# A change to a kernel

A Trainium2 kernel in raw Bass. Each change is traced through the code before it is run; then its result is given, and at the end why.

## The inputs

From the reference program:

~~~python
D_MODEL = 2048
BATCH = 1
SEQ = 128
DEPTH = 2
DEC_BATCH = 1
DEC_SEQ = 128
PAST_LEN = 128
GRID_W = 64
HEAD_DIM = 128
N_HEADS_A = D_MODEL // (2 * HEAD_DIM)
N_HEADS_B = D_MODEL // (2 * HEAD_DIM)
N_KV_B = max(1, N_HEADS_B // 4)
G_B = N_HEADS_B // N_KV_B
NA_ROWS = 8
NA_COLS = 16
WIN_B = 128
BLK = 128
D_RNN = D_MODEL
N_RG_BLOCKS = 16
RG_BLOCK = D_RNN // N_RG_BLOCKS
CONV_W = 4
CONV_PAD_L = 2
RG_C = 8.0
D_FF = 4 * D_MODEL
ROPE_BASE = 10000.0
EPS = 1e-6
NEG = -1e30
N_ATT_LAYERS = (DEPTH + 1) // 2
N_REC_LAYERS = DEPTH // 2
QA_W = N_HEADS_A * HEAD_DIM
QB_W = N_HEADS_B * HEAD_DIM
KVB_W = N_KV_B * HEAD_DIM
D_ATT_IN = 3 * QA_W + QB_W + 2 * KVB_W
D_ATT_OUT = QA_W + QB_W
kernel_name = "hybrid_diffusion_na_swa_rglru_step"
~~~

The reference program's inputs, by name, type and shape:

~~~text
x_prompt: float32 [1, 128, 2048]
x_sample: float32 [1, 128, 2048]
c: float32 [1, 2048]
cache_a_k: float32 [1, 1, 128, 8, 128]
cache_a_v: float32 [1, 1, 128, 8, 128]
cache_b_k: float32 [1, 1, 128, 2, 128]
cache_b_v: float32 [1, 1, 128, 2, 128]
state_rg_fwd: float32 [1, 1, 2048]
state_rg_bwd: float32 [1, 1, 2048]
c_ctx: float32 [2048]
w_ada: float32 [2, 2048, 12288]
b_ada: float32 [2, 12288]
g_pre_mix: float32 [2, 2048]
g_post_mix: float32 [2, 2048]
g_pre_ffn: float32 [2, 2048]
g_post_ffn: float32 [2, 2048]
w_att_in: float32 [1, 2048, 4608]
w_att_out: float32 [1, 2048, 2048]
sink_b: float32 [1, 2, 4]
rpb_a: float32 [1, 8, 15, 31]
w_rec_in: float32 [1, 2048, 4096]
conv_w: float32 [1, 4, 2048]
conv_b: float32 [1, 2048]
w_rg_a: float32 [1, 2, 16, 128, 128]
b_rg_a: float32 [1, 2, 2048]
w_rg_x: float32 [1, 2, 16, 128, 128]
b_rg_x: float32 [1, 2, 2048]
rg_lambda: float32 [1, 2, 2048]
w_rec_out: float32 [1, 2048, 2048]
w_ff1: float32 [2, 2048, 8192]
w_ff2: float32 [2, 8192, 2048]
~~~

## The kernel

This version passes the check below. Parts that the changes do not touch are left out, as marked.

~~~python
import concourse.bass as bass
from concourse import mybir
from contextlib import ExitStack
D = 2048
T = 128
NG = 2
P = 128
KC = D // P
FF = 4 * D
HD = 128
NA = 8
NKV = 2
QKV_W = 3 * NA * HD + NA * HD + 2 * NKV * HD
QA0, KA0, VA0, QB0, KB0, VB0 = 0, 1024, 2048, 3072, 4096, 4352
GRID_W = 64
RPB_ROWS, RPB_COLS = 15, 31
EPS = 1e-6
SCALE = float(HD) ** -0.5
BLK = 512
QKV_BLOCKS = QKV_W // BLK
TILE = 4
NRAW = 4
NSPLIT = 4
GELU_C = 0.7978845608028654
class Sweep:
    def __init__(self, name, n, mode, weight, col0, tiles, blocks, ada, ada_at, order, out, skew=True):
        self.name, self.n, self.mode = name, n, mode
        self.weight, self.col0 = weight, col0
        self.tiles, self.blocks = tiles, blocks
        self.ada, self.ada_at = ada, ada_at
        self.order = order
        self.out = out
        self.skew = skew
        self.halves = 2 * order.count("M")
        assert order.count("M") == tiles * blocks and len(order) % NRAW == 0
# ... lines 36 to 64 left out
def hybrid_step(nc, A, out):
    fp32 = mybir.dt.float32
    fp32r = mybir.dt.float32r
    ALU = mybir.AluOpType
    ACT = mybir.ActivationFunctionType
    AX = mybir.AxisListType.X
    def tiles_of(w):
        return w.rearrange("(t c p) n -> t p c n", c=TILE, p=P)
    W = {
# ... lines 74 to 79 left out
    S = {s.name: s for s in plan(W)}
# ... lines 81 to 84 left out
    with ctx:
        def sb(name, shape, dt=fp32):
            return ctx.enter_context(nc.sbuf_tensor(name, shape, dt))
        def sem(name):
            return ctx.enter_context(nc.semaphore(name))
        raw = sb("raw", [P, NRAW, TILE, BLK])
        w_hi = sb("w_hi", [P, NSPLIT, 2, BLK], fp32r)
        w_lo = sb("w_lo", [P, NSPLIT, 2, BLK], fp32r)
        xt = sb("xt", [P, KC, 2 * NG * T], fp32r)
        x = sb("x", [P, NG, D])
        gate = sb("gate", [P, NG, D])
        R = sb("R", [P, 16384])
        cond = sb("cond", [P, KC, 32])
        ada_rows = sb("ada_rows", [P, BLK])
        bias_rows = sb("bias_rows", [P, BLK])
        gain_rows = sb("gain_rows", [P, BLK])
        ada_cols = sb("ada_cols", [P, 2, KC, NG])
        ident = sb("ident", [P, P])
        flip = sb("flip", [P, P])
        sel = sb("sel", [P, 2])
        vec_a = sb("vec_a", [P, 96])
        vec_r = sb("vec_r", [P, 13 * KC])
        window = sb("window", [P, T])
        rope_cos = sb("rope_cos", [P, 64])
        rope_sin = sb("rope_sin", [P, 64])
        rpb = sb("rpb", [P, 4, T])
        th_a = rpb[:, :, :].rearrange("p (d h) t -> p d (h t)", d=2)
        small = sb("small", [P, 128])
        lam_exp2 = sb("lam_exp2", [P, 2 * KC])
        hidden = R[:, :].rearrange("p (c t) -> p c t", t=NG * T)
        qkv = R[:, 0:NG * QKV_W].rearrange("p (g n) -> p g n", g=NG)
        o = NG * QKV_W
        ctx_k = R[:, o:o + 1280].rearrange("p (h d) -> p h d", d=HD)
        ctx_v = R[:, o + 1280:o + 2560].rearrange("p (h d) -> p h d", d=HD)
        o += 2560
        q_t = R[:, o:o + 1024].rearrange("p (g h t) -> p g h t", g=NG, h=4)
        k_t = R[:, o + 1024:o + 2048].rearrange("p (g h t) -> p g h t", g=NG, h=4)
        ck_t = R[:, o + 2048:o + 2560].rearrange("p (h t) -> p h t", h=4)
# ... lines 123 to 137 left out
        junk = R[:, 4096:8192].rearrange("p (a n) -> p a n", a=4)
        stage = R[:, 2048:2048 + 3 * P].rearrange("p (a k) -> p a k", a=3)
        lam_t = R[:, 3072:3072 + 6 * 2 * KC].rearrange("p (a k) -> p a k", a=6)
        silu_t = R[:, 3584:3584 + 2 * NG * KC].rearrange("p (a k) -> p a k", a=2)
        ssq = small[:, 0:8].rearrange("p (g b) -> p g b", g=NG)
        ssq_x = small[:, 8:12].rearrange("p (g b) -> p g b", g=NG)
        mean = small[:, 12:14]
        rstd = small[:, 14:16]
        half_neg = small[:, 16:18]
        gs = small[:, 32:64].rearrange("p (c g) -> p c g", g=NG)
        mx = small[:, 64:72].rearrange("p (g h) -> p g h", g=NG)
        den = small[:, 72:80].rearrange("p (g h) -> p g h", g=NG)
        sink = small[:, 80:88]
        sink_e = small[:, 88:96].rearrange("p (g h) -> p g h", g=NG)
        states = small[:, 96:96 + 2 * KC]
        state_rows = rpb[0:2 * KC, 0, :]
        CONV_W, CONV_B, B_A, B_X, LAM, H0 = 0, 64, 80, 112, 144, 176
        ps = [ctx.enter_context(nc.psum_tensor(f"bank{i}", [P, BLK], fp32)) for i in range(8)]
        raw_landed = [sem(f"raw_landed{i}") for i in range(NRAW)]
        hi_ready = sem("hi_ready")
        lo_ready = sem("lo_ready")
        half_used = sem("half_used")
        ada_used = sem("ada_used")
        g0_done = sem("g0_done")
        chunk_done = sem("chunk_done")
        out_read_act = sem("out_read_act")
        out_read_dve = sem("out_read_dve")
        lo_copied = sem("lo_copied")
        chunk_read = sem("chunk_read")
        hidden_ready = sem("hidden_ready")
        bias_landed = sem("bias_landed")
        gain_landed = sem("gain_landed")
        ada_row = sem("ada_row")
        ada_small = sem("ada_small")
        ada_fin = sem("ada_fin")
        x_landed = sem("x_landed")
        id_landed = sem("id_landed")
        const_landed = sem("const_landed")
        vec_a_landed = sem("vec_a_landed")
        vec_r_landed = sem("vec_r_landed")
        cache_landed = sem("cache_landed")
        rpb_landed = sem("rpb_landed")
        rg_landed = [sem("rg_landed0"), sem("rg_landed1")]
        stored = sem("stored")
        cleared = sem("cleared")
        dve_step = sem("dve_step")
        vec_turned = sem("vec_turned")
        vec_ready = sem("vec_ready")
        cond_tanh = sem("cond_tanh")
        cond_ready = sem("cond_ready")
        lam_abs = sem("lam_abs")
        lam_exp = sem("lam_exp")
        rg_ready = sem("rg_ready")
        x_ready = sem("x_ready")
        ssq_ready = sem("ssq_ready")
        mean_ready = sem("mean_ready")
        rstd_ready = sem("rstd_ready")
        diag_ready = sem("diag_ready")
# ... lines 196 to 234 left out
        def first(it):
            return isinstance(it, int) and it == 0
        RG_GATES_AT, RG_TANHS_AT, RG_DRIVE_AT, RG_SCAN_AT = (0, 2, 3, 5), (2, 3, 5, 7), (3, 4, 6, 7), (0, 1, 3, 5)
        NORM_BANKS = (6, 7, 5)
        PROB_BANKS = ((0, 1, 2), (0, 1, 2), (0, 1, 2), (5, 6, 7))
        NORM_BEFORE = ("att_in_a", "ff1_0", "rec_in_a", "ff1_1")
        NORM_ADA = {0: 8, 1: 20, 2: 28, 3: 44}
        def heads_of(i):
            if i < 2:
                return True, QA0 + i * BLK, KA0 + i * BLK, VA0 + i * BLK, 4 * i, 4
            return False, QB0 + (i - 2) * BLK, KB0 + (i - 2) * HD, VB0 + (i - 2) * HD, NA + i - 2, 1
        def stream(s, it, p):
            return p % NRAW, 16 * (s.pos0 // NRAW + it * (len(s.order) // NRAW) + p // NRAW + 1)
# ... lines 248 to 262 left out
        def iterations(eng, s, body, before):
            body(s, 0, before)
            if s.n == 2:
                body(s, 1, (s, 0))
            elif s.n > 2:
                with eng.Fori(1, s.n) as it:
                    body(s, it, (s, it - 1))
            return s, s.n - 1
        class Steps:
            def __init__(self, eng, sem):
                self.eng, self.sem, self.n, self.ahead = eng, sem, 0, 0
            def __call__(self, ins):
                self.n += 1
                ins.then_inc(self.sem, 1)
                self.eng.wait_ge(self.sem, self.n + self.ahead)
        @block.sync
        def _(sp):
            def tiles(s, it, before):
                m = a = 0
                for p, kind in enumerate(s.order):
# ... lines 283 to 293 left out
                    if free:
                        sp.wait_ge(*free)
                    sp.dma_start(raw[:, p % NRAW, :, :], w[:, :, bass.ds(col, BLK)]).then_inc(raw_landed[p % NRAW], 16)
            sp.dma_start(stage[0:96, 0, :], A["vectors"][0:96, :]).then_inc(vec_a_landed, 16)
            sp.dma_start(ident[:, :], A["ident"]).then_inc(id_landed, 16)
            sp.dma_start(sel[:, :], A["sel"]).then_inc(id_landed, 16)
            for s in sweeps:
                iterations(sp, s, tiles, None)
        @block.gpsimd
        def _(pool):
            def ada_loads(s, it, before):
                b = s.ada0 + it
                layer, col = s.ada_at
                if not isinstance(b, int) or b > 0:
                    pool.wait_ge(ada_row, b)
                src = A["b_ada"][layer:layer + 1, bass.ds((col + it) * BLK, BLK)]
                pool.dma_start(bias_rows[0:NG, :], src.broadcast_to([NG, BLK])).then_inc(bias_landed, 16)
                if s.ada == "gate":
                    name = "g_post_ffn" if col >= 20 else "g_post_mix"
                    pool.wait_ge(ada_fin, b)
                    src = A[name][layer:layer + 1, bass.ds(it * BLK, BLK)]
                    pool.dma_start(gain_rows[:, :], src.broadcast_to([P, BLK])).then_inc(gain_landed, 16)
            def rsqrt(n):
                pool.wait_ge(mean_ready, n)
                nc.gpsimd.tensor_tensor(rstd, mean, half_neg, ALU.pow).then_inc(rstd_ready, 1)
            pool.wait_ge(cleared, 1)
# ... lines 320 to 324 left out
            pool.dma_start(window[:, :], A["window"]).then_inc(const_landed, 16)
            pool.dma_start(rope_cos[:, :], A["rope_cos"]).then_inc(const_landed, 16)
            pool.dma_start(rope_sin[:, :], A["rope_sin"]).then_inc(const_landed, 16)
            pool.dma_start(sink, A["sink_b"].rearrange("a k g -> a (k g)").broadcast_to([P, 8])).then_inc(const_landed, 16)
            def load_rpb(quad):
                for r in range(2):
                    for rk in range(2):
                        at = 4 * quad * RPB_ROWS * RPB_COLS + (rk - r + 7) * RPB_COLS - 48
                        src = bass.AP(tensor=A["rpb_a"].tensor, offset=at,
                                      ap=[[1, GRID_W], [RPB_ROWS * RPB_COLS, 4], [1, GRID_W]])
                        pool.dma_start(rpb[GRID_W * r:GRID_W * (r + 1), :, GRID_W * rk:GRID_W * (rk + 1)], src)\
                            .then_inc(rpb_landed, 16)
# ... lines 337 to 361 left out
            def rg_loads(s, it, before):
                for j in range(4):
                    if not (first(it) and j < 2):
                        pool.wait_ge(gates_done, 4 * it + j - 1)
                    for k, name in enumerate(("w_rg_a", "w_rg_x")):
                        src = A[name][0, :, bass.ds(4 * it + j, 1), :, :].rearrange("d o k j -> k d (o j)")
                        pool.dma_start(w_rg[:, j % 2, 2 * k:2 * k + 2, :], src).then_inc(rg_landed[j % 2], 16)
                ada_loads(s, it, before)
            pool.wait_ge(xt_ready, 3 * KC // 2)
# ... lines 371 to 386 left out
        def _(pe):
            def ada_tile(s, it, p, a):
                slot, landed = stream(s, it, p)
                b = s.ada0 + it
                pe.wait_ge(raw_landed[slot], landed)
                if a == 0 and not (isinstance(b, int) and b == 0):
                    pe.wait_ge(ada_row, b)
                for j in range(TILE):
                    mm = nc.tensor.matmul(ps[4][32 * j:32 * j + 32, :], cond[:, TILE * a + j, :],
                                          raw[:, slot, j, :], start=(a == 0), stop=(a == TILE - 1))
                mm.then_inc(ada_used, 1)
            def ada_end(s, it):
                b = s.ada0 + it
                pe.wait_ge(ada_row, b + 1)
                if not (isinstance(b, int) and b == 0):
                    pe.wait_ge(ada_fin, b)
                if s.name == "rec_in_a" and isinstance(it, int) and it == s.n - 1:
                    pe.wait_ge(gates_read, 4)
                if s.ada == "cols":
                    for m in range(BLK // P):
                        mm = nc.tensor.matmul(ps[5][:, NG * m:NG * m + NG], ada_rows[:, m * P:(m + 1) * P],
                                              sel[:, :], start=True, stop=True)
                else:
                    for g in range(NG):
                        mm = nc.tensor.matmul(ps[5 + g][:, :], sel[:, g:g + 1].broadcast_to([P, P]),
                                              ada_rows[:, :], start=True, stop=True)
                mm.then_inc(ada_small, 1)
            def token_half(s, h, g, hh, begin, end):
                for k in range(2):
                    c = (2 * hh + k) % KC
                    hi = xt[:, c, g * T:(g + 1) * T]
                    lo = xt[:, c, (NG + g) * T:(NG + g + 1) * T]
                    o = ps[g][:, :]
                    nc.tensor.matmul(o, hi, w_hi[:, h, k, :], start=(begin and k == 0), stop=False)
                    nc.tensor.matmul(o, hi, w_lo[:, h, k, :], start=False, stop=False)
                    mm = nc.tensor.matmul(o, lo, w_hi[:, h, k, :], start=False, stop=(end and k == 1))
                return mm
            def feature_half(s, h, m, hh, begin, end):
                for k in range(2):
                    c = (2 * hh + k) % KC
                    nc.tensor.matmul(ps[m][:, :], w_hi[:, h, k, m * P:(m + 1) * P], xt[:, c, :],
                                     start=(begin and k == 0), stop=False)
                    mm = nc.tensor.matmul(ps[m][:, 0:NG * T], w_lo[:, h, k, m * P:(m + 1) * P],
                                          xt[:, c, 0:NG * T], start=False, stop=(end and k == 1))
                return mm
            def rg_gates(it, j):
# ... lines 433 to 439 left out
                for k in range(4):
                    at = (k % 2) * NG * T
                    mm = nc.tensor.matmul(ps[6 + k // 2][:, at:at + NG * T], w_rg[:, j % 2, k, :],
                                          xc[:, bass.ds(n, 1), :, :].rearrange("p o g t -> p (o g) t"), start=True, stop=True)
                mm.then_inc(gates_done, 1)
            def body(s, it, before):
                lanes = NG if s.mode == "token" else BLK // P
                m = a = 0
                for p, kind in enumerate(s.order):
# ... lines 449 to 456 left out
                    for q in range(2):
# ... lines 458 to 472 left out
                        for lane in range(lanes):
# ... lines 474 to 477 left out
                            else:
                                mm = feature_half(s, h % NSPLIT, lane, hh, hh == 0, False)
                        mm.then_inc(half_used, 1)
                    if t == s.tiles - 1:
                        for lane in range(lanes):
# ... lines 483 to 512 left out
            def turn_normed(n, j0, j1):
                pe.wait_ge(diag_ready, n + 1)
                for j in range(j0, j1):
                    if j == 2:
                        pe.wait_ge(ada_fin, NORM_ADA[n])
                    if j >= 3:
                        pe.wait_ge(mod_ready, n * KC // 2 + j - 2)
                    for c in range(2):
                        for g in range(NG):
                            at = (c * NG + g) * T
                            mm = nc.tensor.matmul(ps[NORM_BANKS[j % 3]][:, at:at + T], x[:, g, (2 * j + c) * P:(2 * j + c + 1) * P],
                                                  diag[:, g, :], start=True, stop=True)
                    mm.then_inc(turned, 1)
            def att_turn(i):
                near, q0, k0, _, h0, nk = heads_of(i)
# ... lines 528 to 539 left out
                for j in range(nk):
# ... lines 541 to 543 left out
                    mm = nc.tensor.transpose(ps[4][:, j * T:(j + 1) * T], ctx_k[:, h0 + j, :], ident[:, :])
                mm.then_inc(qk_turned, 1)
            def att_scores(i):
                near = heads_of(i)[0]
                pe.wait_ge(qk_copied_act, i + 1)
                pe.wait_ge(qk_copied_dve, i + 1)
                for j in range(4):
                    kj = j if near else 0
                    for bank, g, keys in ((5, 0, k_t[:, 0, kj, :]), (6, 1, k_t[:, 1, kj, :]), (7, 1, ck_t[:, kj, :])):
                        mm = nc.tensor.matmul(ps[bank][:, j * T:(j + 1) * T], q_t[:, g, j, :], keys, start=True, stop=True)
                if near:
                    pe.wait_ge(rpb_landed, 16 * 4 * (i + 1))
                    mm = nc.tensor.matmul(ps[4][:, :], flip[:, :], rpb[:, :, :], start=True, stop=True)
                mm.then_inc(scores_done, 1)
            def att_values(i):
                _, q0, _, v0, h0, nk = heads_of(i)
                own_p, own_s, context = (ps[b] for b in PROB_BANKS[i])
                pe.wait_ge(probs_ready, i + 1)
                for j in range(4):
                    nc.tensor.transpose(own_p[:, j * T:(j + 1) * T], prob_p[:, j, :], ident[:, :])
                    nc.tensor.transpose(own_s[:, j * T:(j + 1) * T], prob_s[:, j, 0:T], ident[:, :])
                    mm = nc.tensor.transpose(context[:, j * T:(j + 1) * T], prob_s[:, j, T:2 * T], ident[:, :])
                mm.then_inc(probs_turned, 1)
                pe.wait_ge(probs_copied_act, i + 1)
                pe.wait_ge(probs_copied_dve, i + 1)
                for j in range(nk):
# ... lines 570 to 575 left out
                    mm = nc.tensor.matmul(ps[2][:, cols], ctx_v[:, h0 + j, :],
                                          pc_t[:, j * (4 // nk):(j + 1) * (4 // nk), :], start=False, stop=True)
                mm.then_inc(pv_done, 1)
            for s in sweeps:
                s.xt_ready = None
# ... lines 581 to 585 left out
            S["ff1_1"].xt_ready = (xt_ready, 3 * KC // 2, 1)
            pe.wait_ge(vec_a_landed, 16)
            pe.wait_ge(id_landed, 32)
            nc.tensor.transpose(ps[5][:, 0:96], stage[0:96, 0, :], ident[0:96, 0:96]).then_inc(vec_turned, 1)
            pe.wait_ge(vec_r_landed, 32)
            nc.tensor.transpose(ps[6][:, 0:112], stage[0:112, 1, :], ident[0:112, 0:112])
            nc.tensor.transpose(ps[6][:, 112:208], stage[0:96, 2, :], ident[0:96, 0:96]).then_inc(vec_turned, 1)
            pe.wait_ge(vec_ready, 2)
            pe.wait_ge(cond_ready, 1)
            last = iterations(pe, S["ada0"], body, None)
            ada_end(*last)
            turn_normed(0, 0, 3)
            last = iterations(pe, S["att_in_a"], body, None)
            last = iterations(pe, S["att_in_b"], body, last)
            ada_end(*last)
            att_turn(0)
            att_scores(0)
            for i in range(3):
                att_turn(i + 1)
# ... lines 605 to 616 left out
            pe.wait_ge(scanned, KC)
            nc.tensor.matmul(ps[6][0:2 * KC, 0:P], states, ident[:, :], start=True, stop=True).then_inc(states_turned, 1)
            ada_end(*last)
            pe.wait_ge(state_rows_ready, 1)
# ... lines 621 to 624 left out
        def _(act):
# ... lines 626 to 642 left out
            def split_early(name, h0, h1):
                for h in range(h0, h1):
                    split(S[name], 0, h)
            def out_ready(s, blk, g):
                if g == 0:
                    act.wait_ge(g0_done, s.token0 + blk + 1)
                else:
                    act.wait_ge(half_used, s.half0 + (blk + 1) * 2 * s.tiles)
            def token_out(s, blk, g):
                out_ready(s, blk, g)
                if s.out == "qkv":
                    nc.scalar.activation(qkv[:, g, bass.ds((s.col0 + blk) * BLK, BLK)], ps[g][:, :], ACT.Copy)\
                        .then_inc(out_read_act, 1)
                else:
                    act.wait_ge(out_read_act, NG * (s.token0 + blk) + g)
                    nc.scalar.activation(ps[7][:, :], ps[g][:, :], ACT.Square,
                                         accum_out=ssq[:, g, bass.ds(s.col0 + blk, 1)]).then_inc(out_read_act, 1)
            def feature_out(s, blk, m):
                if m < 3:
                    act.wait_ge(chunk_done, 3 * (s.feature0 + blk) + m + 1)
                else:
                    act.wait_ge(half_used, s.half0 + (blk + 1) * 2 * s.tiles)
                dst = hidden[:, bass.ds(4 * (s.col0 + blk) + m, 1), :]
                if s.out == "xr":
                    dst = gel[:, m:m + 1, :]
                    if m == 0 and not first(blk):
                        act.wait_ge(conv_ready, 4 * blk)
                nc.scalar.activation(dst, ps[m][:, NG * T:2 * NG * T].rearrange("p (o t) -> p o t", o=1), ACT.Copy)\
                    .then_inc(lo_copied, 1)
            def rg_tanhs(it, j):
                n = 4 * it + j
                steps.n, steps.ahead = 0, n * 2
                act.wait_ge(gates_done, n + 1)
                if not first(it):
                    act.wait_ge(scanned, n - 3)
                for d in range(2):
                    cols = [vec_r[:, bass.ds(base + d * KC + n, 1)] for base in (B_A, LAM, B_X)]
                    fast = lam_exp2[:, bass.ds(d * KC + n, 1)]
                    steps(nc.scalar.activation(th_a[:, d, :], ps[6][:, d * NG * T:(d + 1) * NG * T],
                                               ACT.Tanh, scale=0.5, bias=cols[0]))
                    nc.scalar.activation(root[:, j, d, :], th_a[:, d, :], ACT.Tanh, scale=cols[1], bias=cols[1])
                    nc.scalar.activation(decay[:, j, d, :], th_a[:, d, :], ACT.Exp, scale=fast, bias=fast)
                    e = nc.scalar.activation(drive[:, j, d, :], ps[7][:, d * NG * T:(d + 1) * NG * T],
                                             ACT.Tanh, scale=0.5, bias=cols[2])
                e.then_inc(gates_read, 1)
            def rg_roots(it):
                act.wait_ge(gates_read, 4 * it + 4)
                flat = root.rearrange("p c d n -> p (c d n)")
                nc.scalar.activation(flat, flat, ACT.Sqrt).then_inc(roots_ready, 1)
            def gelu_squares(blk):
                act.wait_ge(chunk_read, 4 * (S["rec_in_b"].feature0 + blk) + 4)
                if first(blk):
                    act.wait_ge(conv_ready, KC)
                else:
                    act.wait_ge(y_ready, blk)
                nc.scalar.activation(gel, gr[:, bass.ds(4 * blk, 4), :], ACT.Square,
                                     scale=(0.044715 * GELU_C) ** 0.5).then_inc(gelu_square, 1)
            def gelu_tanhs(blk):
                act.wait_ge(gelu_arg, blk + 1)
                nc.scalar.activation(gel, gel, ACT.Tanh).then_inc(gelu_tanh, 1)
# ... lines 703 to 724 left out
            def flush(last):
                s, it = last
                blk = it * s.blocks + s.blocks - 1
                if s.mode == "token":
                    for g in range(NG):
                        token_out(s, blk, g)
                else:
                    for m in range(4):
                        feature_out(s, blk, m)
            def squares_of_x(n):
                for k in range(4):
                    g, c = divmod(k, 2)
                    if n == 0:
                        act.wait_ge(x_landed, 32)
                    else:
                        act.wait_ge(x_ready, 4 * (n - 1) + k + 1)
                    nc.scalar.activation(junk[:, k, :], x[:, g, c * 1024:(c + 1) * 1024], ACT.Square,
                                         accum_out=ssq_x[:, g, c:c + 1]).then_inc(ssq_ready, 1)
            def norm(n, ahead, h0):
                for j in range(KC // 2):
                    if j >= h0:
                        split_early(ahead, j, j + 1)
                    act.wait_ge(mod_ready, n * KC // 2 + j + 1)
                    nc.scalar.activation(xt[:, 2 * j:2 * j + 2, 0:NG * T],
                                         h_mod[:, j % 2].rearrange("p c g t -> p c (g t)"), ACT.Copy).then_inc(mod_hi, 1)
            def att_copy_qk(i):
                n = heads_of(i)[5] * T
                act.wait_ge(qk_turned, i + 1)
                nc.scalar.activation(q_t[:, 0].rearrange("p h t -> p (h t)"), ps[0][:, :], ACT.Copy)
                nc.scalar.activation(k_t[:, 0].rearrange("p h t -> p (h t)")[:, 0:n], ps[2][:, 0:n], ACT.Copy)\
                    .then_inc(qk_copied_act, 1)
            def att_scale(i):
                act.wait_ge(scores_done, i + 1)
                nc.scalar.activation(prob_s[:, :, T:2 * T], ps[7][:, :].rearrange("p (h t) -> p h t", h=4), ACT.Copy, scale=SCALE)
                if i >= 2:
                    nc.scalar.activation(prob_s[:, :, 0:T], ps[6][:, :].rearrange("p (h t) -> p h t", h=4), ACT.Copy, scale=SCALE)
                nc.scalar.activation(prob_p.rearrange("p h t -> p (h t)"), ps[5][:, :], ACT.Copy, scale=SCALE).then_inc(scores_scaled, 1)
            def att_exp(i):
                act.wait_ge(max_ready, i + 1)
                if i >= 2:
                    nc.scalar.activation(sink_e, sink_e, ACT.Exp)
                for g, pr in ((0, prob_p), (1, prob_s)):
                    for j in range(4):
                        e = nc.scalar.activation(pr[:, j, :], pr[:, j, :], ACT.Exp, bias=mx[:, g, j:j + 1],
                                                 accum_out=den[:, g, j:j + 1])
                e.then_inc(exp_done, 1)
            def att_copy_probs(i):
                q0 = heads_of(i)[1]
                act.wait_ge(probs_turned, i + 1)
                nc.scalar.activation(qkv[:, 0, q0:q0 + BLK], ps[PROB_BANKS[i][0]][:, :], ACT.Copy).then_inc(probs_copied_act, 1)
            def att_heads(i):
                act.wait_ge(pv_done, i + 1)
                for g in range(NG):
                    e = nc.scalar.activation(xt[:, 4 * i:4 * i + 4, g * T:(g + 1) * T],
                                             ps[3 - g][:, :].rearrange("p (h t) -> p h t", h=4), ACT.Copy)
                e.then_inc(heads_hi, 1)
# ... lines 781 to 845 left out
        def _(dve):
            steps = Steps(dve, dve_step)
            V = nc.vector
            def split(s, it, h):
                n = s.half0 + it * s.halves + h
                t, q = divmod(h, 2)
                slot = [i for i, k in enumerate(s.order) if k == "M"][t] % NRAW
                dve.wait_ge(hi_ready, n + 1)
                if s.tiles == 16:
                    c = 2 * h % KC
                    V.tensor_tensor(xt[:, c:c + 2, NG * T:2 * NG * T], hidden[:, 2 * h:2 * h + 2, :],
                                    xt[:, c:c + 2, 0:NG * T].bitcast(fp32), ALU.subtract)
                V.tensor_tensor(w_lo[:, h % NSPLIT, :, :], raw[:, slot, 2 * q:2 * q + 2, :],
                                w_hi[:, h % NSPLIT, :, :].bitcast(fp32), ALU.subtract).then_inc(lo_ready, 1)
            def split_early(name, h0, h1):
                for h in range(h0, h1):
                    split(S[name], 0, h)
            def token_out(s, blk, g):
                if s.out == "op":
                    dve.wait_ge(out_read_act, NG * (s.token0 + blk) + g + 1)
                    dst = gate[:, g, bass.ds((s.col0 + blk) * BLK, BLK)]
                    V.tensor_tensor(dst, ps[g][:, :], dst, ALU.mult).then_inc(out_read_dve, 1)
            def feature_out(s, blk, m):
                n = 4 * (s.feature0 + blk) + m
                dve.wait_ge(lo_copied, n + 1)
                dst = hidden[:, bass.ds(4 * (s.col0 + blk) + m, 1), :].rearrange("p o t -> p (o t)")
                if s.out == "xr":
                    dst = gel[:, m, :]
                V.tensor_tensor(dst, ps[m][:, 0:NG * T], dst, ALU.add).then_inc(chunk_read, 1)
                if s.out == "hidden":
                    dve.wait_ge(chunk_read, n + 1)
                    V.scalar_tensor_tensor(out=dst, in0=dst, scalar=0.0, in1=dst, op0=ALU.max, op1=ALU.mult)\
                        .then_inc(hidden_ready, 1)
            def ada_rows_out(s, it):
                b = s.ada0 + it
                dve.wait_ge(ada_used, TILE * (b + 1))
                dve.wait_ge(bias_landed, 16 * (b + 1))
                if not (isinstance(b, int) and b == 0):
                    dve.wait_ge(ada_small, b)
                V.tensor_tensor(ada_rows[:, :], ps[4][:, :], bias_rows[:, :], ALU.add).then_inc(ada_row, 1)
            def ada_store(s, it):
                b = s.ada0 + it
                dve.wait_ge(ada_small, b + 1)
                if s.ada == "cols":
                    base = s.ada_at[1] - (12 if s.ada_at[1] >= 12 else 0)
                    flat = ada_cols[:, :, :, :].rearrange("p a c g -> p (a c g)")
                    V.tensor_copy(flat[:, bass.ds((base + it) * 4 * NG, 4 * NG)], ps[5][:, 0:4 * NG]).then_inc(ada_fin, 1)
                else:
                    dve.wait_ge(gain_landed, 16 * (s.gate0 + it + 1))
                    for g in range(NG):
                        e = V.tensor_tensor(gate[:, g, bass.ds(it * BLK, BLK)], ps[5 + g][:, :], gain_rows[:, :], ALU.mult)
                    e.then_inc(ada_fin, 1)
# ... lines 898 to 937 left out
            def gate_of(s, blk):
                return {"att_out_a": 12, "att_out_b": 12, "ff2_0": S["ff2_0"].ada0 + blk + 1,
                        "rec_out": S["rec_in_a"].ada0 + 4, "ff2_1": S["ff2_1"].ada0 + blk + 1}[s.name]
            def flush(last):
                s, it = last
                blk = it * s.blocks + s.blocks - 1
                if s.mode == "token":
                    if s.out == "op":
                        dve.wait_ge(ada_fin, gate_of(s, blk))
                    for g in range(NG):
                        token_out(s, blk, g)
                else:
                    for m in range(4):
                        feature_out(s, blk, m)
            def mean_of(sums, b):
                steps(V.tensor_reduce(mean, sums, AX, ALU.add))
                V.tensor_scalar(mean, mean, 1.0 / D, EPS, ALU.mult, ALU.add).then_inc(mean_ready, 1)
            def residual(n, ahead=None):
                dve.wait_ge(out_read_dve, NG * (blocks_done[n] - QKV_BLOCKS))
                mean_of(ssq, 4)
                if ahead:
                    split_early(ahead, 2, 3)
                dve.wait_ge(rstd_ready, 2 * n)
                for k in range(4):
                    g, c = divmod(k, 2)
                    cols = slice(c * 1024, (c + 1) * 1024)
                    V.scalar_tensor_tensor(out=x[:, g, cols], in0=gate[:, g, cols], scalar=rstd[:, g:g + 1],
                                           in1=x[:, g, cols], op0=ALU.mult, op1=ALU.add).then_inc(x_ready, 1)
            def norm_scale(n, ahead, h):
                dve.wait_ge(ssq_ready, 4 * (n + 1))
                mean_of(ssq_x, 2)
                split_early(ahead, h, h + 1)
                dve.wait_ge(rstd_ready, 2 * n + 1)
                for g in range(NG):
                    e = V.tensor_scalar(diag[:, g, :], ident[:, :], rstd[:, g:g + 1], None, ALU.mult)
                e.then_inc(diag_ready, 1)
# ... lines 974 to 978 left out
                def rest(j):
                    dve.wait_ge(mod_hi, n * KC // 2 + j + 1)
                    V.tensor_tensor(xt[:, 2 * j:2 * j + 2, NG * T:2 * NG * T],
                                    h_mod[:, j % 2].rearrange("p c g t -> p c (g t)"),
                                    xt[:, 2 * j:2 * j + 2, 0:NG * T].bitcast(fp32), ALU.subtract).then_inc(xt_ready, 1)
# ... lines 984 to 999 left out
            def rope():
                for n, (c0, c1) in enumerate(((QB0, QB0 + BLK), (QB0 + BLK, KB0), (KB0, VB0))):
# ... lines 1002 to 1010 left out
                    V.tensor_tensor(x1, x1, rope_a[:, 0:h], ALU.subtract)
                    V.tensor_tensor(x2, x2, rope_b[:, 0:h], ALU.add).then_inc(roped, 1)
                    dve.wait_ge(roped, n + 1)
            def att_copy_qk(i):
                n = heads_of(i)[5] * T
                dve.wait_ge(qk_turned, i + 1)
                V.tensor_copy(q_t[:, 1].rearrange("p h t -> p (h t)"), ps[1][:, :])
                V.tensor_copy(k_t[:, 1].rearrange("p h t -> p (h t)")[:, 0:n], ps[3][:, 0:n])
                V.tensor_copy(ck_t.rearrange("p h t -> p (h t)")[:, 0:n], ps[4][:, 0:n]).then_inc(qk_copied_dve, 1)
            def att_max(i):
                near = i < 2
                dve.wait_ge(scores_done, i + 1)
                if near:
                    steps(V.tensor_tensor(rpb[:, :, :], ps[4][:, :].rearrange("p (h t) -> p h t", h=4),
                                          window[:, :].unsqueeze(1).broadcast_to([P, 4, T]), ALU.add))
                    V.scalar_tensor_tensor(out=prob_s[:, :, 0:T], in0=ps[6][:, :].rearrange("p (h t) -> p h t", h=4),
                                           scalar=SCALE, in1=rpb[:, :, :], op0=ALU.mult, op1=ALU.add).then_inc(bias_used, 1)
                    dve.wait_ge(bias_used, i + 1)
                dve.wait_ge(scores_scaled, i + 1)
                V.tensor_reduce(mx[:, 0, :], prob_p, AX, ALU.max)
                steps(V.tensor_reduce(mx[:, 1, :], prob_s, AX, ALU.max))
                if not near:
                    sinks = sink[:, 4 * (i - 2):4 * (i - 1)].unsqueeze(1).broadcast_to([P, NG, 4])
                    steps(V.tensor_tensor(mx, mx, sinks, ALU.max))
                    steps(V.tensor_tensor(sink_e, sinks, mx, ALU.subtract))
                V.tensor_scalar(mx, mx, -1.0, None, ALU.mult).then_inc(max_ready, 1)
            def att_norm(i):
                dve.wait_ge(exp_done, i + 1)
                if i >= 2:
                    steps(V.tensor_tensor(den, den, sink_e, ALU.add))
                steps(V.reciprocal(den, den))
                V.tensor_tensor(prob_p, prob_p, den[:, 0, :].unsqueeze(2).broadcast_to([P, 4, T]), ALU.mult)
                V.tensor_tensor(prob_s, prob_s, den[:, 1, :].unsqueeze(2).broadcast_to([P, 4, 2 * T]), ALU.mult)\
                    .then_inc(probs_ready, 1)
            def att_copy_probs(i):
                q0 = heads_of(i)[1]
                dve.wait_ge(probs_turned, i + 1)
                V.tensor_copy(qkv[:, 1, q0:q0 + BLK], ps[PROB_BANKS[i][1]][:, :])
                V.tensor_copy(pc_t.rearrange("p h t -> p (h t)"), ps[PROB_BANKS[i][2]][:, :]).then_inc(probs_copied_dve, 1)
            def att_heads(i):
                dve.wait_ge(heads_hi, i + 1)
                for g in range(NG):
                    e = V.tensor_tensor(xt[:, 4 * i:4 * i + 4, (NG + g) * T:(NG + g + 1) * T],
                                        ps[3 - g][:, :].rearrange("p (h t) -> p h t", h=4),
                                        xt[:, 4 * i:4 * i + 4, g * T:(g + 1) * T].bitcast(fp32), ALU.subtract)
                e.then_inc(heads_ready, 1)
            def decay_rates():
                lam = vec_r[:, LAM:LAM + 2 * KC]
                L = [lam_t[:, a, :] for a in range(6)]
# ... lines 1060 to 1064 left out
                steps(V.reciprocal(L[2], L[2]))
                steps(V.tensor_tensor(L[2], L[1], L[2], ALU.mult))
                steps(V.tensor_tensor(L[3], L[2], L[2], ALU.mult))
                steps(V.tensor_scalar(L[4], L[3], 1.0 / 17, None, ALU.mult))
                for k in range(15, 1, -2):
                    steps(V.scalar_tensor_tensor(out=L[4], in0=L[4], scalar=1.0 / k, in1=L[3], op0=ALU.add, op1=ALU.mult))
                steps(V.scalar_tensor_tensor(out=L[4], in0=L[4], scalar=1.0, in1=L[2], op0=ALU.add, op1=ALU.mult))
                steps(V.tensor_scalar(L[5], lam, -1.0, 0.0, ALU.mult, ALU.max))
                steps(V.scalar_tensor_tensor(out=L[5], in0=L[4], scalar=2.0, in1=L[5], op0=ALU.mult, op1=ALU.add))
                V.tensor_scalar(lam_exp2[:, :], L[5], -4.0, None, ALU.mult)
                V.tensor_scalar(vec_r[:, H0:H0 + 2 * KC], vec_r[:, H0:H0 + 2 * KC], 2.0, None, ALU.mult)
                V.tensor_scalar(lam, L[5], 2.0, None, ALU.mult).then_inc(rg_ready, 1)
            def convolve(blk):
                def param(base, m):
                    return vec_r[:, bass.ds(base + 4 * blk + m, 1)]
                def wait_taps(k):
                    dve.wait_ge(conv_step, 3 * blk + k)
                dve.wait_ge(chunk_read, 4 * (S["rec_in_a"].feature0 + blk) + 4)
                xs = [xr[:, m] for m in range(4)]
                ys = [xc[:, bass.ds(4 * blk + m, 1)].rearrange("p o g t -> p (o g) t") for m in range(4)]
                for m in range(4):
                    e = V.tensor_scalar(ys[m], xs[m], param(CONV_W + 2 * KC, m), param(CONV_B, m), ALU.mult, ALU.add)
                e.then_inc(conv_step, 1)
                for k, (tap, back) in enumerate(((0, 2), (1, 1))):
                    wait_taps(k + 1)
                    for m in range(4):
                        e = V.scalar_tensor_tensor(out=ys[m][:, :, back:], in0=xs[m][:, :, 0:T - back],
                                                   scalar=param(CONV_W + tap * KC, m), in1=ys[m][:, :, back:],
                                                   op0=ALU.mult, op1=ALU.add)
                    e.then_inc(conv_step, 1)
                wait_taps(3)
                for m in range(4):
                    V.scalar_tensor_tensor(out=ys[m][:, :, 0:T - 1], in0=xs[m][:, :, 1:T],
                                           scalar=param(CONV_W + 3 * KC, m), in1=ys[m][:, :, 0:T - 1],
                                           op0=ALU.mult, op1=ALU.add).then_inc(conv_ready, 1)
            drive_steps, scan_steps = Steps(dve, drive_step), Steps(dve, scan_step)
            def rg_drive(it, j):
                n = 4 * it + j
                drive_steps.n, drive_steps.ahead = 0, 2 * n
                dve.wait_ge(gates_read, n + 1)
                x_c = xc[:, bass.ds(n, 1)].rearrange("p o g t -> p o (g t)").broadcast_to([P, 2, NG * T])
                v = drive[:, j]
                drive_steps(V.scalar_tensor_tensor(out=v, in0=v, scalar=1.0, in1=x_c, op0=ALU.add, op1=ALU.mult))
                drive_steps(V.scalar_tensor_tensor(out=v, in0=decay[:, j], scalar=1.0, in1=v, op0=ALU.add, op1=ALU.mult))
            def rg_scan(it, j):
# ... lines 1110 to 1123 left out
                V.tensor_tensor(xc[:, bass.ds(n, 1)].rearrange("p o g t -> p (o g t)"), root[:, j, 0, :],
                                root[:, j, 1, :], ALU.add).then_inc(scanned, 1)
            def gelu_arguments(blk):
                dve.wait_ge(gelu_square, blk + 1)
                V.scalar_tensor_tensor(out=gel, in0=gel, scalar=GELU_C, in1=gr[:, bass.ds(4 * blk, 4), :],
                                       op0=ALU.add, op1=ALU.mult).then_inc(gelu_arg, 1)
            def outputs(blk):
                dve.wait_ge(gelu_tanh, blk + 1)
                V.scalar_tensor_tensor(out=gel, in0=gel, scalar=1.0, in1=gr[:, bass.ds(4 * blk, 4), :],
                                       op0=ALU.add, op1=ALU.mult).then_inc(gelu_ready, 1)
                dve.wait_ge(gelu_ready, blk + 1)
                dve.wait_ge(scanned, 4 * blk + 4)
                y = xc[:, bass.ds(4 * blk, 4)].rearrange("p c g t -> p c (g t)")
                V.scalar_tensor_tensor(out=y, in0=gel, scalar=0.25, in1=y, op0=ALU.mult, op1=ALU.mult)\
                    .then_inc(y_ready, 1)
            blocks_done = {1: 13, 2: 17, 3: 21, 4: 25}
            V.memset(bias_rows[:, :], 0.0)
            V.memset(half_neg, -0.5)
            steps(V.memset(cond[:, :, :], 0.0))
            V.memset(ssq_x, 0.0).then_inc(cleared, 1)
            dve.wait_ge(vec_turned, 1)
            V.tensor_copy(vec_a[:, :], ps[5][:, 0:96]).then_inc(vec_ready, 1)
            dve.wait_ge(cond_tanh, 1)
            steps(V.scalar_tensor_tensor(out=silu_t[:, 1, :], in0=silu_t[:, 0, :], scalar=1.0, in1=vec_a[:, 0:2 * KC],
                                         op0=ALU.add, op1=ALU.mult))
            V.tensor_scalar(cond[:, :, 0:NG].rearrange("p c g -> p g c"),
                            silu_t[:, 1, :].rearrange("p (g c) -> p g c", g=NG), 0.5, None, ALU.mult).then_inc(cond_ready, 1)
            dve.wait_ge(vec_turned, 2)
            V.tensor_copy(vec_r[:, :], ps[6][:, 0:208]).then_inc(vec_ready, 1)
            dve.wait_ge(vec_ready, 2)
            decay_rates()
            last = iterations(dve, S["ada0"], body, None)
            norm_scale(0, "att_in_a", 0)
            ada_store(*last)
            norm(0, 2 * KC, "att_in_a", 1)
            last = iterations(dve, S["att_in_a"], body, None)
# ... lines 1160 to 1228 left out
_OUTS = [("y_prompt", (1, T, D)), ("y_sample", (1, T, D)),
         ("new_a_k", (1, 1, T, NA, HD)), ("new_a_v", (1, 1, T, NA, HD)),
         ("new_b_k", (1, 1, T, NKV, HD)), ("new_b_v", (1, 1, T, NKV, HD)),
         ("new_rg_fwd", (1, 1, D)), ("new_rg_bwd", (1, 1, D))]
_WHOLE = ["x_prompt", "x_sample", "cache_a_k", "cache_a_v", "cache_b_k", "cache_b_v", "w_ada", "b_ada",
          "g_post_mix", "g_post_ffn", "w_att_in", "w_att_out", "sink_b", "rpb_a", "w_rec_in", "w_rg_a",
          "w_rg_x", "w_rec_out", "w_ff1", "w_ff2"]
def tables(np):
    t = np.arange(T)
    flip = np.zeros((P, P), np.float32)
    flip[(t // GRID_W) * GRID_W + GRID_W - 1 - t % GRID_W, t] = 1
    sel = np.zeros((P, NG), np.float32)
    for j in range(TILE):
        for g in range(NG):
            sel[32 * j + g, g] = 1
    col = t % GRID_W
    start = np.clip(col - 8, 0, GRID_W - 16)[:, None]
    window = np.where((col[None, :] >= start) & (col[None, :] < start + 16), 0.0, -1e30).astype(np.float32)
    inv = np.float32(10000.0) ** (-np.arange(0, 64, 2, dtype=np.float32) / np.float32(64))
    ang = np.concatenate([(t // GRID_W).astype(np.float32)[:, None] * inv,
                          (t % GRID_W).astype(np.float32)[:, None] * inv], axis=1).astype(np.float32)
    return {"ident": np.eye(P, dtype=np.float32), "flip": flip, "sel": sel, "window": window,
            "rope_cos": np.cos(ang), "rope_sin": np.sin(ang)}
def kernel(**inputs):
# ... lines 1253 to 1263 left out
    for name, a in host.items():
        arrays[f"in_{name}"] = a
        A[name] = nc.dram_tensor(f"in_{name}", a.shape, mybir.dt.from_np(a.dtype), kind="ExternalInput").ap()
    for name, shape in _OUTS:
        out[name] = nc.dram_tensor(f"out_{name}", shape, mybir.dt.float32, kind="ExternalOutput").ap()
# ... lines 1269 to 1272 left out
~~~

## The check

Each version is built for the chip and then run in the instruction-level simulator with its race detector on. The run must end, and the outputs must be finite and agree with the reference within bounds. A version can fail by a data race, a semaphore race, a deadlock, NaN or inf, wrong values, a read of memory that it has not written, or a refusal by the build. The simulator fills memory that was never written with NaN and refuses most reads of bytes that still belong to an earlier tile.

## Change 1, to the kernel above

~~~diff
--- before.py
+++ after.py
@@ -95,13 +95,15 @@
         gate = sb("gate", [P, NG, D])
         R = sb("R", [P, 16384])
         cond = sb("cond", [P, KC, 32])
-        ada_rows = sb("ada_rows", [P, BLK])
+        ada_sum = sb("ada_sum", [P, BLK])
+        ada_rows = sb("ada_rows", [P, BLK], fp32r)
         bias_rows = sb("bias_rows", [P, BLK])
         gain_rows = sb("gain_rows", [P, BLK])
         ada_cols = sb("ada_cols", [P, 2, KC, NG])
         ident = sb("ident", [P, P])
         flip = sb("flip", [P, P])
-        sel = sb("sel", [P, 2])
+        sel = sb("sel", [P, 4])
+        sel_r = sb("sel_r", [P, 2], fp32r)
         vec_a = sb("vec_a", [P, 96])
         vec_r = sb("vec_r", [P, 13 * KC])
         window = sb("window", [P, T])
@@ -109,7 +111,7 @@
         rope_sin = sb("rope_sin", [P, 64])
         rpb = sb("rpb", [P, 4, T])
         th_a = rpb[:, :, :].rearrange("p (d h) t -> p d (h t)", d=2)
-        small = sb("small", [P, 128])
+        small = sb("small", [P, 82])
         lam_exp2 = sb("lam_exp2", [P, 2 * KC])
         hidden = R[:, :].rearrange("p (c t) -> p c t", t=NG * T)
         qkv = R[:, 0:NG * QKV_W].rearrange("p (g n) -> p g n", g=NG)
@@ -144,12 +146,12 @@
         mean = small[:, 12:14]
         rstd = small[:, 14:16]
         half_neg = small[:, 16:18]
-        gs = small[:, 32:64].rearrange("p (c g) -> p c g", g=NG)
-        mx = small[:, 64:72].rearrange("p (g h) -> p g h", g=NG)
-        den = small[:, 72:80].rearrange("p (g h) -> p g h", g=NG)
-        sink = small[:, 80:88]
-        sink_e = small[:, 88:96].rearrange("p (g h) -> p g h", g=NG)
-        states = small[:, 96:96 + 2 * KC]
+        gs = small[:, 18:50].rearrange("p (c g) -> p c g", g=NG)
+        mx = small[:, 50:58].rearrange("p (g h) -> p g h", g=NG)
+        den = small[:, 58:66].rearrange("p (g h) -> p g h", g=NG)
+        sink = small[:, 66:74]
+        sink_e = small[:, 74:82].rearrange("p (g h) -> p g h", g=NG)
+        states = rope_cos[:, 0:2 * KC]
         state_rows = rpb[0:2 * KC, 0, :]
         CONV_W, CONV_B, B_A, B_X, LAM, H0 = 0, 64, 80, 112, 144, 176
         ps = [ctx.enter_context(nc.psum_tensor(f"bank{i}", [P, BLK], fp32)) for i in range(8)]
@@ -167,6 +169,7 @@
         hidden_ready = sem("hidden_ready")
         bias_landed = sem("bias_landed")
         gain_landed = sem("gain_landed")
+        ada_step = sem("ada_step")
         ada_row = sem("ada_row")
         ada_small = sem("ada_small")
         ada_fin = sem("ada_fin")
@@ -183,6 +186,7 @@
         dve_step = sem("dve_step")
         vec_turned = sem("vec_turned")
         vec_ready = sem("vec_ready")
+        sel_ready = sem("sel_ready")
         cond_tanh = sem("cond_tanh")
         cond_ready = sem("cond_ready")
         lam_abs = sem("lam_abs")
@@ -307,7 +311,7 @@
                 if not isinstance(b, int) or b > 0:
                     pool.wait_ge(ada_row, b)
                 src = A["b_ada"][layer:layer + 1, bass.ds((col + it) * BLK, BLK)]
-                pool.dma_start(bias_rows[0:NG, :], src.broadcast_to([NG, BLK])).then_inc(bias_landed, 16)
+                pool.dma_start(bias_rows[0:2 * NG, :], src.broadcast_to([2 * NG, BLK])).then_inc(bias_landed, 16)
                 if s.ada == "gate":
                     name = "g_post_ffn" if col >= 20 else "g_post_mix"
                     pool.wait_ge(ada_fin, b)
@@ -405,10 +409,10 @@
                 if s.ada == "cols":
                     for m in range(BLK // P):
                         mm = nc.tensor.matmul(ps[5][:, NG * m:NG * m + NG], ada_rows[:, m * P:(m + 1) * P],
-                                              sel[:, :], start=True, stop=True)
+                                              sel_r[:, :], start=True, stop=True)
                 else:
                     for g in range(NG):
-                        mm = nc.tensor.matmul(ps[5 + g][:, :], sel[:, g:g + 1].broadcast_to([P, P]),
+                        mm = nc.tensor.matmul(ps[5 + g][:, :], sel_r[:, g:g + 1].broadcast_to([P, P]),
                                               ada_rows[:, :], start=True, stop=True)
                 mm.then_inc(ada_small, 1)
             def token_half(s, h, g, hh, begin, end):
@@ -592,6 +596,7 @@
             nc.tensor.transpose(ps[6][:, 112:208], stage[0:96, 2, :], ident[0:96, 0:96]).then_inc(vec_turned, 1)
             pe.wait_ge(vec_ready, 2)
             pe.wait_ge(cond_ready, 1)
+            pe.wait_ge(sel_ready, 1)
             last = iterations(pe, S["ada0"], body, None)
             ada_end(*last)
             turn_normed(0, 0, 3)
@@ -882,7 +887,12 @@
                 dve.wait_ge(bias_landed, 16 * (b + 1))
                 if not (isinstance(b, int) and b == 0):
                     dve.wait_ge(ada_small, b)
-                V.tensor_tensor(ada_rows[:, :], ps[4][:, :], bias_rows[:, :], ALU.add).then_inc(ada_row, 1)
+                V.tensor_tensor(ada_sum[:, :], ps[4][:, :], bias_rows[:, :], ALU.add).then_inc(ada_step, 1)
+                dve.wait_ge(ada_step, 2 * b + 1)
+                V.tensor_copy(ada_rows[:, :], ada_sum[:, :]).then_inc(ada_step, 1)
+                dve.wait_ge(ada_step, 2 * b + 2)
+                V.scalar_tensor_tensor(out=ada_rows[:, :], in0=ada_rows[:, :].bitcast(fp32), scalar=sel[:, 2:3],
+                                       in1=ada_sum[:, :], op0=ALU.mult, op1=ALU.add).then_inc(ada_row, 1)
             def ada_store(s, it):
                 b = s.ada0 + it
                 dve.wait_ge(ada_small, b + 1)
@@ -1146,8 +1156,12 @@
             dve.wait_ge(cond_tanh, 1)
             steps(V.scalar_tensor_tensor(out=silu_t[:, 1, :], in0=silu_t[:, 0, :], scalar=1.0, in1=vec_a[:, 0:2 * KC],
                                          op0=ALU.add, op1=ALU.mult))
-            V.tensor_scalar(cond[:, :, 0:NG].rearrange("p c g -> p g c"),
-                            silu_t[:, 1, :].rearrange("p (g c) -> p g c", g=NG), 0.5, None, ALU.mult).then_inc(cond_ready, 1)
+            for part in range(2):
+                e = V.tensor_scalar(cond[:, :, part * NG:(part + 1) * NG].rearrange("p c g -> p g c"),
+                                    silu_t[:, 1, :].rearrange("p (g c) -> p g c", g=NG), 0.5, None, ALU.mult)
+            e.then_inc(cond_ready, 1)
+            dve.wait_ge(id_landed, 32)
+            V.tensor_copy(sel_r[:, :], sel[:, 0:2]).then_inc(sel_ready, 1)
             dve.wait_ge(vec_turned, 2)
             V.tensor_copy(vec_r[:, :], ps[6][:, 0:208]).then_inc(vec_ready, 1)
             dve.wait_ge(vec_ready, 2)
@@ -1237,10 +1251,11 @@
     t = np.arange(T)
     flip = np.zeros((P, P), np.float32)
     flip[(t // GRID_W) * GRID_W + GRID_W - 1 - t % GRID_W, t] = 1
-    sel = np.zeros((P, NG), np.float32)
+    sel = np.zeros((P, 2 * NG), np.float32)
     for j in range(TILE):
         for g in range(NG):
-            sel[32 * j + g, g] = 1
+            sel[[32 * j + g, 32 * j + NG + g], g] = 1
+            sel[32 * j + NG + g, NG] = -1
     col = t % GRID_W
     start = np.clip(col - 8, 0, GRID_W - 16)[:, None]
     window = np.where((col[None, :] >= start) & (col[None, :] < start + 16), 0.0, -1e30).astype(np.float32)
~~~

### Trace

1. The diff, hunk by hunk.
   - Buffers: `ada_sum` [P,512] is new, `ada_rows` becomes fp32r, `sel` grows to [P,4], `sel_r` [P,2] fp32r is new.
   - `small` shrinks from 128 to 82 columns.
   - `gs`, `mx`, `den`, `sink` and `sink_e` move inside `small`; `states` moves to `rope_cos[:, 0:32]`.
   - Semaphores `ada_step` and `sel_ready` are new.
   - Pool: the bias load covers partitions 0..3 instead of 0..1.
   - PE: `ada_end` reads `sel_r` (banks 5 and 6), and PE waits `sel_ready` once.
   - DVE: `ada_rows_out` becomes three instructions on bank 4, `ada_sum`, `ada_rows` and `sel[:, 2:3]`.
   - DVE start: `cond` columns 0:2 and 2:4 are written, then `sel_r`.
   - Host: the `sel` table is [128,4].

2. Space. Bytes per partition before the change:
   - `raw` 32768, `w_hi` 16384, `w_lo` 16384, `xt` 32768, `x` 16384, `gate` 16384, `R` 65536: 196608 together.
   - `cond` 2048 and three row buffers 6144: 204800.
   - `ada_cols` 256, `ident` and `flip` 1024, `sel` 8: 206088.
   - `vec_a` 384, `vec_r` 832, `window` 512, rope tables 512, `rpb` 2048, `small` 512, `lam_exp2` 128: 211016.

   The change adds 2048 + 8 + 8 and removes 46 × 4 = 184, so 1880 more: 212896. The Trainium skill's SBUF page gives 224 − 16 = 208 KiB usable, which is 212992. That leaves 96 bytes. Padding to 32 bytes would raise `sel` to 32, `sel_r` to 32 and `small` to 352, for 212960, which still fits. A coarser padding could overflow, and the allocator's rounding is not on the page. By the printed bytes it fits.

3. Do the new views of `small` overlap or run past its end? `half_neg` ends at 18; `gs` is 18:50 (32), `mx` 50:58, `den` 58:66, `sink` 66:74, `sink_e` 74:82. They abut and end exactly at 82. The old gap 18:32 had no name in the printed lines. No overlap.

4. Could `states` in `rope_cos` clobber a live table? `rope_cos` is loaded by the pool DMA at the start (`const_landed`) and serves `rope()`, which runs on DVE during the attention layer. `states` is read by PE after `pe.wait_ge(scanned, KC)`, in the recurrent layer. `rope()` ends each round with `dve.wait_ge(roped, n + 1)`, so its reads of the table are over before DVE goes on to the recurrent work. The write to `states` sits in the left-out part of `rg_scan`; its width of 32 columns is unchanged and fits in 64. The lifetimes are disjoint.

5. Arithmetic of the hi/lo trick. PE writes `ps[4][32*j:32*j+32]` from `cond[:, TILE*a+j, :]`, 32 columns wide. With the two `part` writes, rows 32j+0,1 hold the two groups and rows 32j+2,3 hold the same again; columns 4..31 of `cond` are zero from the memset. The bias now lands on rows 0..3, so both copies at j=0 carry it, and the others have zero from `V.memset(bias_rows...)`.
   - Row 0: `sel[:, 2]` is 0, so the last instruction writes 0·hi + sum, rounded to fp32r: hi.
   - Row 2: `sel[2, 2]` = −1, so −hi + sum: the remainder, rounded to fp32r.
   - `sel` column 0 is 1 at rows 32j+0 and 32j+2; column 1 at 32j+1 and 32j+3.

   PE therefore sums hi + lo over all four j. The table's line `sel[32 * j + NG + g, NG] = -1` sets column 2 for both g. Identical copies on rows 0 and 2 are needed and hold: same stationary values, same moving data, same bias. The values are right to about twice fp32r's width.

6. Is everything PE reads finite? All 128 rows of bank 4 are written by the four 32-row matmuls, and `bias_rows` was memset in full before `cleared`, for which pool waits before its DMAs. So `ada_sum`, and from it every row of `ada_rows`, is defined; rows 4..31 of each quadrant are zero.

7. `ada_step` counts. Block b adds two. b=0: wait 1 after the add, wait 2 after the copy. A middle block, b=12: 24 have come before, waits 25 and 26. b=43 waits 87 and 88. Only DVE increments and waits on it, and the next increment is issued after the previous wait, so each wait has one meaning. Does every block pass here with b rising by one? The old `TILE * (b + 1)` and `16 * (b + 1)` waits in the same function require that same b. Closed.

8. Hazards across blocks. `ada_sum` is overwritten at b+1 while the third instruction of b reads it: DVE waits `ada_small` ≥ b+1 there, PE raises it only after `pe.wait_ge(ada_row, b + 1)`, and `ada_row` now rides on that third instruction. The first write of `ada_rows` in block b+1 follows the same `ada_small` wait, so PE's earlier reads are done. Bank 4 and `bias_rows` are refilled only after `ada_row`, which now comes later than their reader. The intermediate rounded `ada_rows` cannot be seen by PE, since `ada_row` has not risen.

9. Within the function, each instruction reads its predecessor's output across a wait, which is needed because the skill's VectorE page says DRAIN does not make a same-engine read-after-write safe. The third instruction reads and writes `ada_rows` element for element in place; both tensor inputs start at partition 0, as does the pointer scalar, so the quadrant hang does not arise.

10. First reads of `sel` and `sel_r`. DVE waits `id_landed` ≥ 32, the full sum of the `ident` and `sel` loads, before copying `sel_r` and so before any `ada_rows_out`. PE waits `sel_ready` before the first sweep. Could this lock up? SP issues both loads before its sweeps with nothing ahead of them, and DVE's wait needs nothing from PE. PE's earlier transposes raise `vec_turned` before the new wait. No cycle.

11. `cond`: the memset is followed by a `steps` wait, and `silu_t` too; the increment is on the second of two in-order DVE writes, and the engine's queue is strict FIFO. PE waits `cond_ready`. Closed.

12. Operand legality. Both operands of the `ada_end` matmuls are now fp32r, with writers (`tensor_copy`, `scalar_tensor_tensor`) that write fp32r. Outputs are [128,2] and [128,512], within one bank. The stationary `sel_r[:, g:g+1].broadcast_to([P, P])` has step 0; the Trainium skill does not say that fp32r forbids this, nor a moving width of 2, so a builder rule remains an open doubt. The bias DMA to four partitions is plain and still adds 16.

13. Weighing. No certain fault was found. Remaining doubts are the 96 bytes of spare space and an unstated fp32r rule for the broadcast operand or the two-column moving operand. The riskiest new access is the in-place rewrite of `ada_rows` between its two forms; `dve.wait_ge(ada_step, 2 * b + 2)` orders it on DVE and the moved `ada_row` increment hides it from PE. The forecast is a pass, with a build refusal as the likeliest alternative.

Verdict before the run: it passes the check (chance of passing: 81 in 100).

### Result

The version was refused by the build.

~~~text
AssertionError: ran out of SBUF while allocating tensor lam_exp2 (dt.float32[128, 32]); need 128B, have 24B (base=229320, top=229344)
  line 1284, in kernel: hybrid_step(nc, A, out)
  line 115, in hybrid_step: lam_exp2 = sb("lam_exp2", [P, 2 * KC])
  line 87, in sb: return ctx.enter_context(nc.sbuf_tensor(name, shape, dt))
~~~

## Trying a fix

The message says `lam_exp2`, [128, 32] fp32, needs 128 bytes per partition and finds 24: base=229320, top=229344. The shortage is 104 bytes. Recounted, the printed buffers before it total 212768 bytes, so the base lies 16552 above that sum. Step 2 reserved only 16384, and top is 32 below 229376. Before the change 1776 bytes were spare; `ada_sum` adds 2048, `sel` 8 and `sel_r` 8, while `small` returns 184, which is 1880 more. `ada_sum` sets it off but is needed. A repair must free at least 104 bytes. `vec_a[:, 0:2 * KC]` is exactly 32 columns. Its printed reader is the `silu_t` step, finished before `decay_rates()` writes `lam_exp2`. The activation behind `cond_tanh`, which likely reads it too, is awaited before that step.

~~~diff
--- before.py
+++ after.py
@@ -113,5 +113,5 @@
         th_a = rpb[:, :, :].rearrange("p (d h) t -> p d (h t)", d=2)
         small = sb("small", [P, 82])
-        lam_exp2 = sb("lam_exp2", [P, 2 * KC])
+        lam_exp2 = vec_a[:, 0:2 * KC]
         hidden = R[:, :].rearrange("p (c t) -> p c t", t=NG * T)
         qkv = R[:, 0:NG * QKV_W].rearrange("p (g n) -> p g n", g=NG)
~~~

The view asks for no memory, so the printed allocations end at 229320, 24 bytes below top. DVE orders the overwrite by `vec_ready`, `cond_tanh` and the `steps` wait; the first norm starts at column `2 * KC`, beyond the view. The risks are a left-out late reader of columns 0:32, a left-out allocation above 24 bytes, and a hidden fp32r refusal of `sel_r`. The first two look unlikely, so a pass is expected. Chance of passing: 80 in 100.

The patched version passed the check.

The run confirms that `lam_exp2` can live in `vec_a[:, 0:2 * KC]`: the version builds and passes, though the patched version was not run on a chip. The patch cures the fault by requesting 128 bytes less and gives up no part of the change; `vec_a` only loses its first 32 columns after `silu_t`. The try guessed at left-out readers and allocations. Its "1776 bytes were spare" is an estimate that keeps today's alignment gaps; 32-byte starts would give 1792.

## Why change 1 failed

The rule comes from the message: every buffer taken with `nc.sbuf_tensor` must end at or below the builder's top, which is 32 bytes below the 229376 that the SBUF page's 224 KiB gives.

Of the 168 bytes by which the base exceeds the printed sum and the 16384-byte scratch, 32-byte starts would explain 40 (`sel` 16 to 32, `sel_r` 8 to 32). The other 128 are in no printed line and are likely a builder reserve. Before the change a spare of well over a kilobyte hid both; `lam_exp2` is merely the request that met the end.

On a chip. The build refuses this version, so no program exists and nothing reaches a chip.

The trace in hindsight. Step 2 went wrong. Its buffer sum, 212896 with `lam_exp2`, is right, and so is 212960 when padded to 32 bytes. It then took "≈208 KiB" as exactly 212992, assumed no other resident bytes, and closed with "By the printed bytes it fits." The 96 bytes of margin were smaller than the unlisted amounts: 32 off the top, 40 of likely alignment and 128 more, 200 in all. The "≈" and a spare of under 0.05 percent should have made a build refusal the forecast; a repacked `small` and `states` moved into `rope_cos` already showed space being squeezed. The step named only coarser padding as a danger.

Step 12's doubt about the fp32r broadcast and two-column operands was unfounded for this check: the patched version keeps them and passes. Step 10 says that SP has nothing ahead of the `ident` and `sel` loads. The load of `stage[0:96, 0, :]` is issued ahead of them, but no wait is, so its conclusion holds.

To carry over. When a change adds a per-partition buffer and the hand total lands within a few hundred bytes of an approximate SBUF limit, count start alignment and builder reserves against the margin, and treat an unproven fit as a likely refusal.
